# A change to a kernel

A Trainium2 kernel in Tile for eight cores. Each change is traced through the code before it is run; then its result is given, and at the end why.

## The inputs

From the reference program:

~~~python
D_MODEL = 2048
BATCH = 1
SEQ = 256
DEPTH = 1
D_MIX = D_MODEL
ATTN_WIDTH = D_MIX // 2
SSM_WIDTH = D_MIX - ATTN_WIDTH
DIFF_HEAD_DIM = 64
N_DIFF_HEADS = ATTN_WIDTH // (2 * DIFF_HEAD_DIM)
SSM_GROUP = 16
N_SSM_GROUPS = SSM_WIDTH // SSM_GROUP
SSM_STATE = 64
D_FF = ((8 * D_MODEL) // 3 + 255) // 256 * 256
Q_BLOCK = 128
DT_MIN = 1e-3
DT_MAX = 1e-1
LN_EPS = 1e-5
RMS_EPS = 1e-5
DEEPNORM_ALPHA = (2 * DEPTH) ** 0.25
DEEPNORM_BETA = (8 * DEPTH) ** -0.25
FFN_RES_WEIGHT = 0.5
N_SUBLAYERS = 3
IN_COLS = 3 * ATTN_WIDTH + SSM_WIDTH
kernel_name = 'hymba_style_diffattn_s5_macaron_deepnorm_adaln'
~~~

The reference program's inputs, by name, type and shape, before any split over the cores:

~~~text
x: bfloat16 [1, 256, 2048]
c: bfloat16 [1, 2048]
w_cond: bfloat16 [1, 2048, 18432]
b_cond: bfloat16 [1, 18432]
ffn1_w1: bfloat16 [1, 2048, 5632]
ffn1_w3: bfloat16 [1, 2048, 5632]
ffn1_w2: bfloat16 [1, 5632, 2048]
w_in: bfloat16 [1, 2048, 4096]
lambda_q1: bfloat16 [1, 64]
lambda_k1: bfloat16 [1, 64]
lambda_q2: bfloat16 [1, 64]
lambda_k2: bfloat16 [1, 64]
subln_g: bfloat16 [1, 128]
ssm_a_re: bfloat16 [1, 64, 64]
ssm_a_im: bfloat16 [1, 64, 64]
ssm_log_dt: bfloat16 [1, 64]
ssm_b_re: bfloat16 [1, 64, 64, 16]
ssm_b_im: bfloat16 [1, 64, 64, 16]
ssm_c_re: bfloat16 [1, 64, 16, 64]
ssm_c_im: bfloat16 [1, 64, 16, 64]
ssm_d: bfloat16 [1, 1024]
glu_w: bfloat16 [1, 1024, 1024]
glu_b: bfloat16 [1, 1024]
w_out: bfloat16 [1, 2048, 2048]
ffn2_w1: bfloat16 [1, 2048, 5632]
ffn2_w3: bfloat16 [1, 2048, 5632]
ffn2_w2: bfloat16 [1, 5632, 2048]
ln_g: bfloat16 [1, 3, 2048]
ln_b: bfloat16 [1, 3, 2048]
~~~

## The kernel

This version passes the check below. Parts that the changes do not touch are left out, as marked.

~~~python
import math
from concourse import mybir
import concourse.bass as bass
from concourse.masks import make_identity
BF = mybir.dt.bfloat16
F32 = mybir.dt.float32
I32 = mybir.dt.int32
OP = mybir.AluOpType
AF = mybir.ActivationFunctionType
AX = mybir.AxisListType
A8 = ("core_a", "core_b", "hbm")
GROUPS = [list(range(8))]
D = 2048
KC = 16
F = 704
FC = 6
T = 4
NCH = 32
ALPHA = 2.0 ** 0.25
EPS = 1e-5
# ... lines 21 to 48 left out
def bc(ap, axis, n):
    ap = ap.unsqueeze(axis)
    shape = list(ap.shape)
    shape[axis] = n
    return ap.broadcast_to(shape)
def kernel(tc, ins, outs):
    nc = tc.nc
    V, S, PE, G, SY = nc.vector, nc.scalar, nc.tensor, nc.gpsimd, nc.sync
# ... lines 57 to 64 left out
    with ExitStack() as es:
        cst, wts, wrk, psm = [es.enter_context(p) for p in pools]
        def ps(dtype=F32):
            n = 512 if dtype == F32 else 1024
            return psm.tile([128, n], dtype, tag="ps", name="ps")
# ... lines 70 to 80 left out
        def wload(o, i, us):
            inst = SY.dma_start(out=o, in_=i)
# ... lines 83 to 92 left out
        class Exchange:
            count, last = 0, None
            def __init__(self, tile, **kw):
                self.tile, self.kw = tile, kw
                self.cm = tc.collective(replica_groups=GROUPS, shared_outs=[tile[:]], sems=1, stream=Exchange.count % 3)
                Exchange.count += 1
                self.cc = self.cm.__enter__()
            def send(self, inap):
                (r,) = self.cc.sems
                block = nc.cur_bb.bb.instructions
                start = len(block)
                inc = self.cc.remote_dma_broadcast_einops(self.tile[:], inap, remote_sem=r, **self.kw)
                (trigger,) = [x for x in block[start:] if isinstance(x, mybir.InstRemoteDMABroadcastHostgenTriggerAnt)]
                if Exchange.last is not None:
                    tc.add_manual_dep(trigger, Exchange.last.name, mybir.DependencyInfo(
                        mybir.DependencyClass.NoSync, mybir.DependencyReason.DATA), reason="order")
                Exchange.last = trigger
                self.cc.wait_inc(r, inc, acquire=[self.tile[:]])
                self.cm.__exit__(None, None, None)
                return self.tile
        GATHER = "R p f -> S p R f"
        def open_cond(n):
            return Exchange(wrk.tile([128, 8, n], F32, tag="mr", name="mr"), repeat=GATHER)
        def open_rs():
            return Exchange(wrk.tile([128, D], BF, tag="x4", bufs=3, name="rcv"), rearrange="R (S t) d -> S (R t) d")
        def open_u():
            return Exchange(wrk.tile([128, 8, KC * 16], BF, tag="x4", bufs=3, name="uT"), repeat=GATHER)
# ... lines 120 to 126 stand in the diff
        ]
        pending = []
        def open_next():
            if order:
                pending.append(order.pop(0)())
        def exchange(inap):
            open_next()
            return pending.pop().send(inap)
        es.enter_context(tc.manual_schedule(engines={
            mybir.EngineType.PE, mybir.EngineType.Activation, mybir.EngineType.DVE, mybir.EngineType.SP}))
        ident = cst.tile([128, 128], BF, name="ident")
        make_identity(nc, ident[:])
        onesm = cst.tile([128, 128], BF, name="onesm")
        V.memset(onesm[:], 1.0 / D)
        sel = cst.tile([128, 16], BF, name="sel")
        gmask = cst.tile([128, 8], F32, name="gmask")
        with nc.allow_low_precision(reason="0/1 masks"):
            V.tensor_reduce(out=sel[:], in_=ident[:].rearrange("p (r t) -> p t r", r=8), axis=AX.X, op=OP.add)
        V.tensor_reduce(out=gmask[:], in_=ident[:].rearrange("p (g h) -> p g h", g=8), axis=AX.X, op=OP.add)
        cmask = cst.tile([128, 128], BF, name="cmask")
# ... lines 147 to 152 stand in the diff
        V.memset(sgn[0:64, :], 1.0)
        V.memset(sgn[64:128, :], -1.0)
        cT = cst.tile([128, 2], BF, name="cT")
        S.dma_start(out=cT[:], in_=ins["c"][0].rearrange("(k p) -> p k", p=128))
        ldt = cst.tile([128, 8], BF, name="ldt")
        S.dma_start(out=ldt[:], in_=ins["ssm_log_dt"][0].partition_broadcast(128))
        brow = cst.tile([72, 2, 128], BF, name="brow")
        S.dma_start(out=brow[:], in_=ins["b_cond"][0].rearrange("(a q f) -> q a f", a=2, q=72))
        lrow = cst.tile([96, 128], BF, name="lrow")
        S.dma_start(out=lrow[0:48, :], in_=ins["ln_g"][0].rearrange("s (k f) -> (s k) f", f=128))
        S.dma_start(out=lrow[48:96, :], in_=ins["ln_b"][0].rearrange("s (k f) -> (s k) f", f=128))
        prow = cst.tile([8, 2, 128], BF, name="prow")
        G.dma_start(out=prow[:, 0, 0:64], in_=ins["ssm_a_re"][0])
        G.dma_start(out=prow[:, 1, 0:64], in_=ins["ssm_a_im"][0])
        crow = cst.tile([128, 3, 64], BF, name="crow")
        for j, nme in enumerate(("ssm_c_re", "ssm_c_im")):
            G.dma_start(out=crow[:, j, :], in_=ins[nme][0].rearrange("g h n -> (g h) n"))
        BA = cst.tile([128, 8, 16], BF, name="BA")
        BBp = cst.tile([128, 8, 16], BF, name="BBp")
        for lo, nme in ((0, "ssm_b_re"), (64, "ssm_b_im")):
            G.dma_start(out=BA[lo:lo + 64, :, :], in_=ins[nme][0].rearrange("g n h -> n g h"))
        vrow = cst.tile([3, 128], BF, name="vrow")
        for j, nme in enumerate(("ssm_d", "glu_b", "subln_g")):
            G.dma_start(out=vrow[j:j + 1, :], in_=ins[nme][:, :])
        lamr = cst.tile([128, 4, 64], BF, name="lamr")
        for j, nme in enumerate(("lambda_q1", "lambda_k1", "lambda_q2", "lambda_k2")):
            G.dma_start(out=lamr[:, j, :], in_=ins[nme][0].partition_broadcast(128))
        xin = wrk.tile([128, 2, D], BF, tag="b8", bufs=4, name="xin")
        wcv = ins["w_cond"][0].rearrange("(k p) (i c) -> p k i c", p=128, c=D)
        wct = {}
        def load_cond(i):
            for k in range(2):
                wct[i, k] = wts.tile([128, D], BF, tag="wc", bufs=6, name="wct")
# ... lines 186 to 222 left out
        xo = wrk.tile([128, 2, 256], BF, name="xo")
# ... lines 224 to 227 left out
        modv = {}
# ... lines 229 to 252 left out
        class Up:
# ... lines 254 to 258 left out
                self.sil = [wrk.tile([128, n], F32, tag="t1k", bufs=8, name="sil") for _ in range(6)]
            def mm(self, i, kc):
                c = chunks[i]
                lo = 640 if c[0] == "x" else c[1] * 128 + (0 if c[0] == 1 else F + 64)
                PE.matmul(self.acc[i], lhsT=self.w13[kc // 2][:, kc % 2, lo:lo + 128], rhs=self.rhs(kc),
                          start=(kc == 0 and i % self.per == 0), stop=(kc == KC - 1), skip_group_check=True)
            def kcs(self, lo, hi):
                for kc in range(lo, hi):
                    for i in range(11):
                        self.mm(i, kc)
            def tail(self, split):
                acc, sil, hT = self.acc, self.sil, self.hT
                for b in range(0, 11, self.per):
                    part = range(b, min(b + self.per, 11))
                    for i in part:
                        for kc in range(split, KC):
                            self.mm(i, kc)
                    for i in part:
                        c = chunks[i]
                        if c[0] == 1:
                            if c[1] == 0:
                                S.activation(out=sil[5][0:64, :], in_=acc[i][0:64, :], func=AF.Silu)
                            else:
                                S.activation(out=sil[c[1] - 1][64:128, :], in_=acc[i][0:64, :], func=AF.Silu)
                            S.activation(out=sil[c[1]][0:64, :], in_=acc[i][64:128, :], func=AF.Silu)
                        elif c[0] == "x":
                            S.activation(out=sil[4][64:128, :], in_=acc[i][0:64, :], func=AF.Silu)
                            V.tensor_tensor(out=hT[0:64, 5, :], in0=sil[5][0:64, :], in1=acc[i][64:128, :], op=OP.mult)
                        else:
                            V.tensor_tensor(out=hT[:, c[1], :], in0=sil[c[1]][:], in1=acc[i], op=OP.mult)
        def evac(o, i, k):
            if k % 2:
                S.copy(out=o, in_=i)
            else:
                V.tensor_copy(o, i)
        def down(w2, hs, y, stream=0, hooks={}):
            banks = [ps() for _ in range(4)] if stream else None
            def mm(p, fc, nb):
                kk = min(128, F - fc * 128)
                PE.matmul(p[:], lhsT=hs(fc, kk), rhs=w2[fc][:kk, nb * 512:(nb + 1) * 512],
                          start=(fc == 0), stop=(fc == FC - 1))
# ... lines 300 to 302 left out
            for nb in range(4):
                p = banks[nb] if stream else ps()
                for fc in range(stream, FC):
                    mm(p, fc, nb)
                evac(y[:, nb * 512:(nb + 1) * 512], p[:], nb)
                if nb in hooks:
                    hooks[nb]()
        def reduce_scatter(y, stream):
# ... lines 311 to 346 stand in the diff
                return [
                    lambda: V.scalar_tensor_tensor(out=t[:], in0=y[:], scalar=y[:], in1=w[:], op0=OP.mult, op1=OP.mult),
                    lambda: V.scalar_tensor_tensor(out=o, in0=t[:], scalar=1.5, in1=y[:], op0=OP.add, op1=OP.mult),
                ]
            return [
                lambda: V.tensor_scalar(out=y[:].bitcast(I32), in0=v.bitcast(I32), scalar1=-0.5,
                                        scalar2=float(0x5F3759DF), op0=OP.mult, op1=OP.add),
                lambda: V.tensor_scalar(out=w[:], in0=v, scalar1=-0.5, scalar2=None, op0=OP.mult),
            ] + step(y[:]) + step(dst)
        def weave(a, b):
            a, b = list(a), list(b)
            while a or b:
                if a:
                    a.pop(0)()
                if b:
                    b.pop(0)()
        class Ln:
            def __init__(self, s, h, rcv):
                self.s, self.h, self.rcv = s, h, rcv
# ... lines 366 to 430 stand in the diff
        kT = wrk.tile([128, 256], BF, name="kT")
        vv = wrk.tile([128, 2, 128], BF, name="vv")
        chs = wrk.tile([128, 2, 2, 8, NCH + 1], BF, name="chs")
        V.memset(chs[:, 0, :, :, 0:1], 0.0)
        u1, u2, r1, r2, r3 = {}, {}, {}, {}, {}
        mix = {}
        class Mix:
# ... lines 438 to 440 left out
            def proj(self, b, dst, eng, w=0):
                p = ps()
                warm(p, w)
                for kc in range(KC):
                    PE.matmul(p[:, 0:128].rearrange("p (r t) -> p r t", r=8), lhsT=win[b][:, kc, :],
                              rhs=urhs(u1[self.h], kc), start=(kc == 0), stop=(kc == KC - 1))
                if eng is S:
                    S.copy(out=dst, in_=p[:, 0:128])
                else:
                    V.tensor_copy(dst, p[:, 0:128])
            def s_in(self):
                self.sT = wrk.tile([128, 128], BF, tag="sT", bufs=2, name="sT")
                self.proj(3, self.sT[:], S if self.h else V, 0 if self.h else 10)
            def s_in2(self):
                zp = ps()
                self.zv = zp[:].rearrange("p (v g c) -> p v g c", v=2, g=8)
                self.sv = self.sT[:].rearrange("p (c s) -> p c s", s=T)
                for g in range(8):
                    for v in range(2):
                        for s in range(T):
                            PE.matmul(self.zv[:, v, g, :], lhsT=Wm[g // 4][:, g % 4, s, v * 64:v * 64 + 128],
                                      rhs=self.sv[:, :, s], start=(s == 0), stop=(s == T - 1))
                self.yp = ps()
                self.yv = self.yp[:, 0:128].rearrange("p (c s) -> p c s", s=T)
                for k in range(T):
                    PE.matmul(self.yv[:, :, k:T], lhsT=Kz[:, k].rearrange("p g h -> p (g h)"), rhs=self.sv[:, :, 0:T - k],
                              start=(k == 0), stop=False, skip_group_check=True)
            def q(self):
                self.proj(0, qT[:, self.hs], S)
            def k(self):
                self.proj(1, kT[:, self.hs], S)
            def v(self):
                self.vT = wrk.tile([128, 128], BF, tag="vT", bufs=2, name="vT")
                self.proj(2, self.vT[:], S)
            def v2(self):
                p = ps(BF)
                PE.transpose(p[:, 0:128], self.vT[:], ident[:])
                V.tensor_copy(vv[:, self.h, :], p[:, 0:128])
            def rotate(self):
                self.cosv = tab[:, 0, :, self.h * NCH:(self.h + 1) * NCH]
                self.sinv = tab[:, 1, :, self.h * NCH:(self.h + 1) * NCH]
                za = wrk.tile([128, 8, NCH], F32, tag="t1k", bufs=8, name="za")
                zb = wrk.tile([128, 8, NCH], F32, tag="t1k", bufs=8, name="zb")
                rt = lambda t: t[:].rearrange("p g c -> p (g c)")
                self.hq = wrk.tile([128, 8, NCH], F32, tag="hq", bufs=2, name="hq")
                steps = [
                    lambda: V.tensor_tensor(out=za[:], in0=self.zv[:, 0], in1=self.cosv, op=OP.mult),
                    lambda: V.tensor_tensor(out=zb[:], in0=self.zv[:, 1], in1=self.sinv, op=OP.mult),
                    lambda: V.tensor_tensor(out=za[:], in0=za[:], in1=zb[:], op=OP.add),
                    lambda: V.tensor_tensor_scan(out=rt(self.hq), data0=rt(Rt), data1=rt(za), initial=0.0,
                                                 op0=OP.mult, op1=OP.add),
                    lambda: V.tensor_tensor(out=chs[:, self.h, 0, :, 1:NCH + 1], in0=self.hq[:], in1=self.cosv, op=OP.mult),
                    lambda: V.tensor_tensor(out=chs[:, self.h, 1, :, 1:NCH + 1], in0=self.hq[:], in1=self.sinv, op=OP.mult),
                ]
                if self.h == 0:
                    cy = wrk.tile([128, 8, 1], F32, name="cy")
                    self.cy = cy
                    steps += [
                        lambda: V.tensor_tensor(out=cy[:], in0=self.hq[:, :, NCH - 1:NCH], in1=r5[:, T, :].unsqueeze(2), op=OP.mult),
                        lambda: V.tensor_copy(chs[:, 1, :, :, 0:1], chs[:, 0, :, :, NCH:NCH + 1]),
# ... lines 501 to 504 left out
            def s_out(self):
                n = 0
                for v, tabz in ((0, Pz), (1, Qz)):
                    for g in range(8):
                        for s in range(T):
                            n += 1
                            PE.matmul(self.yv[:, :, s], lhsT=tabz[:, s, g * 128:(g + 1) * 128], rhs=chs[:, self.h, v, g, 0:NCH],
                                      start=False, stop=(n == 16 * T), skip_group_check=True)
            def gelu(self):
# ... lines 514 to 516 left out
                S.activation(out=q3[:], in_=ys[:], func=AF.Square)
                V.scalar_tensor_tensor(out=q3[:], in0=q3[:], scalar=1.0 / GA, in1=ys[:], op0=OP.add, op1=OP.mult)
                S.activation(out=q3[:], in_=q3[:], func=AF.Tanh, scale=GA * GB)
                self.g2 = wrk.tile([128, 128], BF, tag="g2", bufs=2, name="g2")
                V.scalar_tensor_tensor(out=self.g2[:], in0=q3[:], scalar=1.0, in1=ys[:], op0=OP.add, op1=OP.mult)
                self.gT = exchange(self.g2[:])
            def scores(self):
                self.kl = (self.h + 1) * 128
                self.nm = wrk.tile([128, 4], F32, tag="nm", bufs=2, name="nm")
                self.ex = wrk.tile([128, 2, 256], BF, tag="t1k", bufs=8, name="ex")
                for c in range(2):
                    p = ps()
                    cs = slice(c * 64, c * 64 + 64)
                    PE.matmul(p[:, 0:self.kl], lhsT=qT[cs, self.hs], rhs=kT[cs, 0:self.kl], start=True, stop=False, skip_group_check=True)
                    PE.matmul(p[:, self.kl - 128:self.kl], lhsT=ident[:], rhs=cmask[:], start=False, stop=True, skip_group_check=True)
                    V.reduce_max(out=self.nm[:, c:c + 1], in_=p[:, 0:self.kl], axis=AX.X)
                    V.tensor_scalar(out=self.nm[:, c:c + 1], in0=self.nm[:, c:c + 1], scalar1=-0.125, scalar2=None, op0=OP.mult)
                    S.activation(out=self.ex[:, c, 0:self.kl], in_=p[:, 0:self.kl], func=AF.Exp, bias=self.nm[:, c:c + 1], scale=0.125,
                                 accum_out=self.nm[:, 2 + c:3 + c])
            def weights(self):
                V.reciprocal(out=self.nm[:, 2:4], in_=self.nm[:, 2:4])
                V.tensor_tensor(out=self.nm[:, 3:4], in0=self.nm[:, 3:4], in1=nlam, op=OP.mult)
                wf = wrk.tile([128, 256], F32, tag="t1k", bufs=8, name="wf")
# ... lines 540 to 543 left out
            def attend_a(self):
                p = ps(BF)
                for kb in range(self.h + 1):
                    PE.transpose(p[:, kb * 128:(kb + 1) * 128], self.wb[:, kb * 128:(kb + 1) * 128], ident[:])
                self.wT = wrk.tile([128, 256], BF, tag="wT", bufs=2, name="wT")
                V.tensor_copy(self.wT[:, 0:self.kl], p[:, 0:self.kl])
            def attend_b(self):
                wT = self.wT
                po = ps()
                for kb in range(self.h + 1):
                    PE.matmul(po[:, 0:128], lhsT=wT[:, kb * 128:(kb + 1) * 128], rhs=vv[:, kb, :], start=(kb == 0), stop=(kb == self.h))
                sq = wrk.tile([128, 128], F32, tag="sq", bufs=2, name="sq")
                ssq = wrk.tile([128, 1], F32, tag="ssq", bufs=2, name="ssq")
                S.activation(out=sq[:], in_=po[:, 0:128], func=AF.Square, accum_out=ssq[:])
                self.on = on = wrk.tile([128, 128], BF, tag="on", bufs=2, name="on")
                return [
                    lambda: V.tensor_scalar(out=ssq[:], in0=ssq[:], scalar1=1.0 / 128, scalar2=EPS, op0=OP.mult, op1=OP.add),
                    *rsqrt1(ssq[:], ssq[:]),
                    lambda: V.tensor_scalar(out=on[:], in0=po[:, 0:128], scalar1=ssq[:], scalar2=None, op0=OP.mult),
                ]
            def attend_c(self):
                on = self.on
                p = ps(BF)
                PE.transpose(p[:, 0:128], on[:], ident[:])
                self.aT = wrk.tile([128, 128], BF, tag="aT", bufs=2, name="aT")
                V.tensor_scalar(out=self.aT[:], in0=p[:, 0:128], scalar1=sbl[:], scalar2=None, op0=OP.mult)
            def glu(self):
                p = ps()
                for r in range(8):
                    PE.matmul(p[:, 0:128], lhsT=gluw[:, r, :], rhs=self.gT[:, r, :], start=(r == 0), stop=(r == 7))
                t2h = wrk.tile([128, 128], F32, tag="t2h", bufs=2, name="t2h")
                S.activation(out=t2h[:], in_=p[:, 0:128], func=AF.Tanh, bias=gbh[:], scale=0.25)
                self.sm = wrk.tile([128, 128], BF, tag="sm", bufs=2, name="sm")
                V.scalar_tensor_tensor(out=self.sm[:], in0=t2h[:], scalar=1.0, in1=self.g2[:], op0=OP.add, op1=OP.mult)
            def outproj(self):
                y = new_y()
                for nb in range(4):
                    p = ps()
                    for a, src in enumerate((self.aT, self.sm)):
                        PE.matmul(p[:], lhsT=src[:], rhs=wo[a][:, nb * 512:(nb + 1) * 512], start=(a == 0), stop=(a == 1))
                    evac(y[:, nb * 512:(nb + 1) * 512], p[:], nb)
                r2[self.h] = reduce_scatter(y, self.h)
        sc = cst.tile([128, 2], BF, name="sc")
        sct = cst.tile([128, 2], F32, name="sct")
        S.activation(out=sct[:], in_=cT[:], func=AF.Tanh, scale=0.5)
        V.tensor_scalar(out=sct[:], in0=sct[:], scalar1=0.5, scalar2=0.5, op0=OP.mult, op1=OP.add)
        V.tensor_tensor(out=sc[:], in0=sct[:], in1=cT[:], op=OP.mult)
# ... lines 591 to 603 stand in the diff
                p = ps(BF)
                pv = p[:, 0:512].rearrange("p (k t) -> p k t", k=4)
                for j in range(4):
                    kc = q * 4 + j
                    PE.transpose(pv[:, j, :], xin[:, h, kc * 128:(kc + 1) * 128], ident[:])
                evac(xT[:, q * 4:q * 4 + 4, h * 128:(h + 1) * 128], pv, q)
# ... lines 610 to 619 left out
        for b in (3, 0, 1, 2):
            t = wts.tile([128, 2, 2 * F], BF, tag="w13", bufs=8, name="win")
            win[b] = t[:].rearrange("p a b -> p (a b)")[:, 0:2048].rearrange("p (k j) -> p k j", k=KC)
# ... lines 623 to 627 left out
        for a in range(2):
            wo.append(wts.tile([128, D], BF, tag="w2", bufs=6, name="wo"))
# ... lines 630 to 634 left out
        ffn2.up(4)
        ffn2.down(4)
        load_cond(8)
        ffn2.up(4)
# ... lines 639 to 649 stand in the diff
        V.tensor_copy(prow[:, :, 64:128], prow[:, :, 0:64])
        V.tensor_copy(crow[:, 2, :], crow[:, 0, :])
        V.tensor_copy(BBp[0:64, :, :], BA[64:128, :, :])
        V.tensor_copy(BBp[64:128, :, :], BA[0:64, :, :])
        p = ps(BF)
        for j in range(2):
            PE.transpose(p[:, j * 8:j * 8 + 8], prow[:, j, :], ident[:8, :8])
        PE.transpose(p[:, 16:19], vrow[:], ident[:3, :3])
        V.tensor_scalar(out=crow[:, 1, :], in0=crow[:, 1, :], scalar1=-1.0, scalar2=None, op0=OP.mult)
        for j in range(2):
            PE.transpose(p[:, 128 + j * 128:256 + j * 128],
                         crow[:].rearrange("p a n -> p (a n)")[:, j * 64:j * 64 + 128], ident[:])
# ... lines 662 to 664 left out
        CAv = CA[:, 0, :].rearrange("p (g h) -> p g h", g=8)
        CBv = CA[:, 1, :].rearrange("p (g h) -> p g h", g=8)
        dcol = vcol[:, 0:1]
        gbh = cst.tile([128, 1], F32, name="gbh")
        V.tensor_scalar(out=gbh[:], in0=vcol[:, 1:2], scalar1=0.5, scalar2=None, op0=OP.mult)
        sbl = cst.tile([128, 1], F32, name="sbl")
        V.tensor_scalar(out=sbl[:], in0=vcol[:, 2:3], scalar1=4.0 * (1.0 - LAMBDA_INIT), scalar2=None, op0=OP.mult)
        cond_fin((0, 1), mr)
        sc1 = cst.tile([128, 16], F32, name="sc1")
        V.tensor_scalar(out=sc1[:], in0=modv[1], scalar1=1.0, scalar2=None, op0=OP.add)
        u0 = wrk.tile([128, KC, 256], BF, tag="b8", bufs=4, name="u0")
        for kc in range(KC):
            if kc % 3 == 2:
                S.activation(out=u0[:, kc, :], in_=xT[:, kc, :], func=AF.Identity,
                             bias=modv[0][:, kc:kc + 1], scale=sc1[:, kc:kc + 1])
            else:
                V.tensor_scalar(out=u0[:, kc, :], in0=xT[:, kc, :], scalar1=sc1[:, kc:kc + 1],
                                scalar2=modv[0][:, kc:kc + 1], op0=OP.mult, op1=OP.add)
# ... lines 683 to 693 stand in the diff
        G.iota(iot[:], pattern=[[1, 64]], base=0, channel_multiplier=0, allow_small_or_imprecise_dtypes=True)
        rho, th, kk_, nu = [small(n, 8) for n in ("rho", "th", "kk", "nu")]
        V.tensor_tensor(out=rho[:], in0=apar[:, 0, :], in1=dt[:], op=OP.mult)
        V.tensor_tensor(out=th[:], in0=apar[:, 1, :], in1=dt[:], op=OP.mult)
        V.tensor_scalar(out=kk_[:], in0=th[:], scalar1=1.0 / (2 * math.pi), scalar2=RND, op0=OP.mult, op1=OP.add)
        V.tensor_scalar(out=kk_[:], in0=kk_[:], scalar1=RND, scalar2=None, op0=OP.subtract)
        C1 = 6.28125
        V.scalar_tensor_tensor(out=th[:], in0=kk_[:], scalar=-C1, in1=th[:], op0=OP.mult, op1=OP.add)
        V.scalar_tensor_tensor(out=th[:], in0=kk_[:], scalar=-(2 * math.pi - C1), in1=th[:], op0=OP.mult, op1=OP.add)
        V.tensor_scalar(out=nu[:], in0=th[:], scalar1=1.0 / (2 * math.pi), scalar2=None, op0=OP.mult)
        def frac(dst, src, shift):
            V.tensor_scalar(out=dst, in0=src, scalar1=shift, scalar2=RND, op0=OP.add, op1=OP.add)
            V.tensor_scalar(out=dst, in0=dst, scalar1=RND, scalar2=None, op0=OP.subtract)
            V.scalar_tensor_tensor(out=dst, in0=src, scalar=shift, in1=dst, op0=OP.add, op1=OP.subtract)
        r5 = small("r5", T + 1, 8)
        V.tensor_tensor(out=r5[:], in0=bc(rho[:], 1, T + 1), in1=bc(iot[:, 0:T + 1], 2, 8), op=OP.mult)
        S.activation(out=r5[:], in_=r5[:], func=AF.Exp)
        tn = small("tn", 8)
        S.activation(out=tn[:], in_=rho[:], func=AF.Tanh, scale=0.5)
        x5 = small("x5", T + 1, 8)
        V.tensor_tensor(out=x5[:], in0=bc(nu[:], 1, T + 1), in1=bc(iot[:, 0:T + 1], 2, 8), op=OP.mult)
# ... lines 715 to 717 left out
        S.activation(out=cs5[:], in_=cs5[:], func=AF.Sin, scale=TWO_PI)
        sh = small("sh", 8)
        S.activation(out=sh[:], in_=nu[:], func=AF.Sin, scale=TWO_PI / 2)
        lr, li, sli = [small(n, T + 1, 8) for n in ("lr", "li", "sli")]
        V.tensor_tensor(out=lr[:], in0=r5[:], in1=cs5[:, 0], op=OP.mult)
        V.tensor_tensor(out=li[:], in0=r5[:], in1=cs5[:, 1], op=OP.mult)
        V.tensor_scalar(out=sli[:], in0=li[:], scalar1=sgn[:], scalar2=None, op0=OP.mult)
        em1, nr, ni, t1, t2, den = [small(n, 8) for n in ("em1", "nr", "ni", "t1", "t2", "den")]
        V.tensor_scalar(out=t1[:], in0=tn[:], scalar1=-1.0, scalar2=1.0, op0=OP.mult, op1=OP.add)
        V.reciprocal(out=t1[:], in_=t1[:])
        V.scalar_tensor_tensor(out=em1[:], in0=tn[:], scalar=2.0, in1=t1[:], op0=OP.mult, op1=OP.mult)
        V.tensor_tensor(out=t2[:], in0=sh[:], in1=sh[:], op=OP.mult)
        V.tensor_tensor(out=nr[:], in0=em1[:], in1=cs5[:, 0, 1, :], op=OP.mult)
        V.scalar_tensor_tensor(out=nr[:], in0=t2[:], scalar=-2.0, in1=nr[:], op0=OP.mult, op1=OP.add)
        V.scalar_tensor_tensor(out=ni[:], in0=em1[:], scalar=1.0, in1=cs5[:, 1, 1, :], op0=OP.add, op1=OP.mult)
        ar, ai = apar[:, 0, :], apar[:, 1, :]
        V.tensor_tensor(out=den[:], in0=ar, in1=ar, op=OP.mult)
        V.tensor_tensor(out=t1[:], in0=ai, in1=ai, op=OP.mult)
        V.tensor_tensor(out=den[:], in0=den[:], in1=t1[:], op=OP.add)
        V.reciprocal(out=den[:], in_=den[:])
        cr, ci = small("cr", 8), small("ci", 8)
        def cross(dst, a, b, c_, d_, op):
# ... lines 740 to 742 left out
            V.tensor_tensor(out=dst, in0=t1[:], in1=den[:], op=OP.mult)
        cross(cr[:], nr[:], ar, ni[:], ai, OP.add)
        cross(ci[:], ni[:], ar, nr[:], ai, OP.subtract)
        er, ei, t4 = small("er", T, 8), small("ei", T, 8), small("t4", T, 8)
        V.tensor_tensor(out=er[:], in0=lr[:, 0:T], in1=bc(cr[:], 1, T), op=OP.mult)
        V.tensor_tensor(out=t4[:], in0=li[:, 0:T], in1=bc(ci[:], 1, T), op=OP.mult)
        V.tensor_tensor(out=er[:], in0=er[:], in1=t4[:], op=OP.subtract)
        V.tensor_tensor(out=ei[:], in0=lr[:, 0:T], in1=bc(ci[:], 1, T), op=OP.mult)
        V.tensor_tensor(out=t4[:], in0=li[:, 0:T], in1=bc(cr[:], 1, T), op=OP.mult)
        V.tensor_tensor(out=ei[:], in0=ei[:], in1=t4[:], op=OP.add)
        V.tensor_scalar(out=ei[:], in0=ei[:], scalar1=sgn[:], scalar2=-1.0, op0=OP.mult, op1=OP.mult)
        def combine(dst, a, av, b, bv, n, op):
            f1 = wrk.tile([128, T + 1, 8, 16], F32, tag="ysb", bufs=2, name="f1")
            f2 = wrk.tile([128, T + 1, 8, 16], F32, tag="ysb", bufs=2, name="f2")
            V.tensor_tensor(out=f1[:, 0:n], in0=bc(a, 3, 16), in1=bc(av, 1, n), op=OP.mult)
            V.tensor_tensor(out=f2[:, 0:n], in0=bc(b, 3, 16), in1=bc(bv, 1, n), op=OP.mult)
            V.tensor_tensor(out=dst.rearrange("p k g h -> p (k g h)"),
                            in0=f1[:, 0:n].rearrange("p k g h -> p (k g h)"),
                            in1=f2[:, 0:n].rearrange("p k g h -> p (k g h)"), op=op)
        Wal = wrk.tile([128, T, 8, 16], BF, name="Wal")
        combine(Wal[:], er[:], BA[:], ei[:], BBp[:], T, OP.add)
        Pal = wrk.tile([128, T + 1, 8, 16], BF, name="Pal")
        combine(Pal[:], lr[:], CAv, sli[:], CBv, T + 1, OP.add)
        Pz = wrk.tile([128, T, 1024], BF, tag="b8", bufs=4, name="Pz")
        Qz = wrk.tile([128, T, 1024], BF, tag="b8", bufs=4, name="Qz")
        Bx = wrk.tile([128, 1024], BF, tag="gT", bufs=2, name="Bx")
        S.copy(out=Bx[:], in_=zero[:].broadcast_to([128, 1024]))
        def spread(eng, dst, src):
            eng.tensor_copy(dst[:, 0:1008].rearrange("p (g x) -> p g x", x=144)[:, :, 0:16], src[:, 0:7, :])
            eng.tensor_copy(dst[:, 1008:1024], src[:, 7, :])
        spread(V, Bx[:], Wal[:, 0])
        for t in (Pz, Qz):
            S.copy(out=t[:].rearrange("p s x -> p (s x)"), in_=zero[:].broadcast_to([128, T * 1024]))
        Qal = wrk.tile([128, T, 8, 16], BF, name="Qal")
        combine(Qal[:], lr[:, 1:T + 1], CBv, sli[:, 1:T + 1], CAv, T, OP.subtract)
        Rt = wrk.tile([128, 8, NCH], F32, name="Rt")
        V.tensor_copy(Rt[:], bc(r5[:, T, :], 2, NCH))
        V.memset(Rt[:, :, 0:1], 0.0)
        Kz = wrk.tile([128, T, 8, 16], BF, name="Kz")
        p = ps()
        pv = p[:].rearrange("p (g k h) -> p g k h", g=8, k=T)
        for g in range(8):
            PE.matmul(pv[:, g], lhsT=Bx[:, g * 128:(g + 1) * 128], rhs=Pal[:, 0:T, g, :], start=True, stop=True)
        Wt = wrk.tile([128, T, 192], BF, tag="gT", bufs=2, name="Wt")
        p = ps(BF)
        for k in range(T):
            PE.transpose(p[:, k * 128:(k + 1) * 128], Wal[:, k].rearrange("p g h -> p (g h)"), ident[:])
# ... lines 790 to 796 left out
        V.tensor_scalar(out=th[:], in0=nu[:], scalar1=float(T), scalar2=None, op0=OP.mult)
        frac(n4[:], th[:], 0.0)
        xt = wrk.tile([128, 8, 64], F32, tag="ysb", bufs=2, name="xt")
        V.tensor_tensor(out=xt[:], in0=bc(n4[:], 2, 64), in1=bc(iot[:], 1, 8), op=OP.mult)
        frac(tab[:, 0], xt[:], 0.25)
        frac(tab[:, 1], xt[:], 0.0)
        for s in range(T):
            spread(G, Pz[:, s, :], Pal[:, s + 1])
            spread(G, Qz[:, s, :], Qal[:, s])
# ... lines 806 to 810 left out
        S.activation(out=tab[:], in_=tab[:], func=AF.Sin, scale=TWO_PI)
        V.tensor_scalar(out=tab[:, 1], in0=tab[:, 1], scalar1=sgn[:], scalar2=None, op0=OP.mult)
# ... lines 813 to 815 left out
        lm = cst.tile([128, 2, 64], F32, name="lm")
        ls = cst.tile([128, 4], F32, name="ls")
        lv = lamr[:].rearrange("p (a b) n -> p a b n", b=2)
        V.tensor_tensor(out=lm[:], in0=lv[:, :, 0, :], in1=lv[:, :, 1, :], op=OP.mult)
        V.tensor_reduce(out=ls[:, 0:2], in_=lm[:], axis=AX.X, op=OP.add)
# ... lines 821 to 835 stand in the diff
        lb.stats(w=10)
        u1[1] = lb.send()
        A, B = mix[0], mix[1] = Mix(0), Mix(1)
        A.s_in()
        V.tensor_tensor(out=ls[:, 2:3], in0=ls[:, 1:2], in1=ls[:, 0:1], op=OP.subtract)
        V.tensor_scalar(out=ls[:, 3:4], in0=ls[:, 2:3], scalar1=-LAMBDA_INIT, scalar2=None, op0=OP.add)
        nlam = ls[:, 3:4]
        la.residual()
# ... lines 844 to 846 left out
        weave(A.rotate(), [])
# ... lines 848 to 858 left out
        weave(ab, B.rotate())
        B.q()
        mp = cond_mm((5, 6, 7))
        mr = cond_ex((5, 6, 7), mp, "m")
        A.glu()
        A.attend_c()
# ... lines 865 to 873 stand in the diff
        la.sums()
# ... lines 875 to 884 stand in the diff
        h2 = [wrk.tile([128, FC, 256], BF, tag="hT", bufs=2, name="hT") for _ in range(2)]
        warm(ps(), 8)
        ua = Up(ffn2.w13, lambda kc: urhs(u2[0], kc), 128, h2[0][:, :, 0:128])
# ... lines 888 to 892 left out
        lb.rcv = r2[1]
# ... lines 894 to 897 left out
        lb.stats(w=0)
        u2[1] = lb.send()
        mr = cond_ex((8,), mp, "m")
        ua.tail(12)
        la.residual()
        lb.residual()
        la, lb = Ln(2, 0, None), Ln(2, 1, None)
        y = new_y()
# ... lines 906 to 914 stand in the diff
        la.stats(w=0)
        ub_.kcs(9, 12)
        ub_.tail(12)
        y = new_y()
        down(ffn2.w2, lambda fc, kk: h2[1][:kk, fc, 0:128], y, stream=4, hooks={0: la.finish})
        lb.rcv = reduce_scatter(y, 1)
        lb.sums(14)
        lb.resid()
        lb.stats()
        lb.finish()
~~~

## The check

Each version is built for the chip and then run in the instruction-level simulator with its race detector on. The run must end, and the outputs must be finite and agree with the reference within bounds. A version can fail by a data race, a semaphore race, a deadlock, NaN or inf, wrong values, a read of memory that it has not written, or a refusal by the build. The simulator fills memory that was never written with NaN and refuses most reads of bytes that still belong to an earlier tile. Tile gives a tile its slot at its first write; tiles of one tag take their slots in the order in which the code first writes them, while other ready work may be reordered; a deadlock over slots is found when the kernel is built.

## Change 1, to the kernel above

~~~diff
--- before.py
+++ after.py
@@ -120,7 +120,7 @@
         def open_g():
             return Exchange(wrk.tile([128, 8, 128], BF, tag="gT", bufs=2, name="gT"), repeat=GATHER)
         def open_out():
-            return Exchange(wrk.tile([128, D], BF, tag="x4", bufs=3, name="fr"), repeat="R t d -> S (R t) d")
+            return Exchange(wrk.tile([128, 8, 256], BF, tag="x4", bufs=3, name="fr"), repeat=GATHER)
         order = [
             lambda: open_cond(32), open_rs, lambda: open_cond(48), open_rs, open_u, open_u, open_g, lambda: open_cond(48),
             open_rs, open_g, open_u, open_rs, open_u, lambda: open_cond(16), open_rs, open_out, open_rs, open_out,
@@ -147,6 +147,14 @@
         G.memset(cmask[:], 0.0)
         G.affine_select(out=cmask[:], in_=cmask[:], compare_op=OP.is_ge, fill=NEG, base=0,
                         pattern=[[-1, 128]], channel_multiplier=1)
+        selz = cst.tile([128, 135], BF, name="selz")
+        V.memset(selz[:], 0.0)
+        V.tensor_copy(selz[:, 7:135].rearrange("p (t j) -> p t j", j=8)[:, :, 0], sel[:])
+        blk = cst.tile([128, 128], F32, name="blk")
+        selt = cst.tile([128, 16], F32, name="selt")
+        V.tensor_reduce(out=selt[:], in_=ident[:].rearrange("p (t j) -> p t j", j=8), axis=AX.X, op=OP.add)
+        V.tensor_scalar(out=blk[:].rearrange("p (t j) -> p t j", j=8), in0=bc(selt[:], 2, 8), scalar1=1.0 / D,
+                        scalar2=None, op0=OP.mult)
         zero = cst.tile([128, 1], BF, name="zero")
         V.memset(zero[:], 0.0)
         sgn = cst.tile([128, 1], F32, name="sgn")
@@ -311,36 +319,35 @@
             return exchange(y[:])
         def new_y():
             return wrk.tile([128, D], BF, tag="ysb", bufs=2, name="ysb")
-        def lnconst(name):
-            return cst.tile([128, 16], F32, name=name)
         def ln_g(s):
             return lnT[:, s * 16:(s + 1) * 16]
         def ln_b(s):
             return lnT[:, 48 + s * 16:48 + (s + 1) * 16]
-        gfac, Gm, Bm, gA, bA = {}, {}, {}, {}, {}
-        def make_gate(s, i, f):
-            gfac[s] = lnconst("gf%d" % s)
-            V.tensor_scalar(out=gfac[s][:], in0=modv[i], scalar1=1.0, scalar2=f, op0=OP.add, op1=OP.mult)
-        def make_mod(s, sh, scl):
-            sp1 = lnconst("sp1_%d" % s)
-            V.tensor_scalar(out=sp1[:], in0=modv[scl], scalar1=1.0, scalar2=None, op0=OP.add)
-            Gm[s], Bm[s], gA[s], bA[s] = [lnconst(x + str(s)) for x in ("Gm", "Bm", "gA", "bA")]
-            V.tensor_tensor(out=Gm[s][:], in0=ln_g(s), in1=sp1[:], op=OP.mult)
-            V.tensor_tensor(out=Bm[s][:], in0=ln_b(s), in1=sp1[:], op=OP.mult)
-            V.tensor_tensor(out=Bm[s][:], in0=Bm[s][:], in1=modv[sh], op=OP.add)
-            V.tensor_scalar(out=gA[s][:], in0=ln_g(s), scalar1=ALPHA, scalar2=None, op0=OP.mult)
-            V.tensor_scalar(out=bA[s][:], in0=ln_b(s), scalar1=ALPHA, scalar2=None, op0=OP.mult)
-        def rsqrt(dst, v, n):
-            y = wrk.tile([128, 16], F32, tag="rs", bufs=4, name="rsy")[:, 0:n]
-            t = wrk.tile([128, 16], F32, tag="rs", bufs=4, name="rst")[:, 0:n]
-            w = wrk.tile([128, 16], F32, tag="rs", bufs=4, name="rsw")[:, 0:n]
-            V.tensor_scalar(out=y.bitcast(I32), in0=v.bitcast(I32), scalar1=-0.5, scalar2=float(0x5F3759DF),
-                            op0=OP.mult, op1=OP.add)
-            V.tensor_scalar(out=w, in0=v, scalar1=-0.5, scalar2=None, op0=OP.mult)
-            for it in range(2):
-                V.tensor_tensor(out=t, in0=y, in1=y, op=OP.mult)
-                V.tensor_tensor(out=t, in0=t, in1=w, op=OP.mult)
-                V.scalar_tensor_tensor(out=(dst if it == 1 else y), in0=t, scalar=1.5, in1=y, op0=OP.add, op1=OP.mult)
+        tok = {}
+        def tok_vec(s, i, f, sh=None, scl=None):
+            n = 1 if sh is None else 3
+            gb = wrk.tile([128, 3, 16], BF, tag="gb", bufs=1, name="gb")
+            V.tensor_scalar(out=gb[:, 0, :], in0=modv[i], scalar1=1.0, scalar2=f, op0=OP.add, op1=OP.mult)
+            if n == 3:
+                t = wrk.tile([128, 16], F32, tag="gbt", bufs=1, name="gbt")
+                V.scalar_tensor_tensor(out=gb[:, 1, :], in0=modv[scl], scalar=1.0, in1=ln_g(s), op0=OP.add, op1=OP.mult)
+                V.scalar_tensor_tensor(out=t[:], in0=modv[scl], scalar=1.0, in1=ln_b(s), op0=OP.add, op1=OP.mult)
+                V.tensor_tensor(out=gb[:, 2, :], in0=t[:], in1=modv[sh], op=OP.add)
+            tok[s] = gb, n
+        def to_rows(p, col, src):
+            for q in range(2):
+                PE.transpose(p[:, col + q * 128:col + (q + 1) * 128],
+                             bc(src.rearrange("p (j q) -> p q j", q=2)[:, q, :], 1, 16), ident[:])
+        def tok_rows(s):
+            gb, n = tok[s]
+            p = ps(BF)
+            for a in range(n):
+                to_rows(p, a * 256, gb[:, a, :])
+            tk = wrk.tile([128, 3, 256], BF, tag="tok", bufs=1, name="tok")
+            S.copy(out=tk[:, 0, :], in_=p[:, 0:256])
+            if n == 3:
+                S.copy(out=tk[:, 1:3, :].rearrange("p a f -> p (a f)"), in_=p[:, 256:768])
+            tok[s] = tk
         def rsqrt1(dst, v):
             y, t, w = [wrk.tile([128, 1], F32, tag="r1", bufs=6, name="r1") for _ in range(3)]
             def step(o):
@@ -366,65 +373,59 @@
             def sums(self, w=0):
                 hp = ps()
                 warm(hp, w)
-                for kc in range(KC):
-                    PE.matmul(hp[:, kc * 16:kc * 16 + 16], lhsT=self.rcv[:, kc * 128:(kc + 1) * 128], rhs=sel[:],
-                              start=True, stop=True)
+                for j in range(8):
+                    PE.matmul(hp[:, 0:256], lhsT=selz[:, 7 - j:135 - j], rhs=self.rcv[:, j * 256:(j + 1) * 256],
+                              start=(j == 0), stop=(j == 7))
                 self.hp = hp
             def resid(self):
-                hp = self.hp
-                z = wrk.tile([128, KC, 16], F32, tag="t1k", bufs=8, name="z")
-                V.tensor_tensor(out=z[:], in0=hp[:, 0:256].rearrange("p (k t) -> p k t", t=16),
-                                in1=bc(gfac[self.s][:], 2, 16), op=OP.mult)
-                V.tensor_tensor(out=z[:], in0=z[:], in1=xa[self.h][:], op=OP.add)
-                self.z = z
-                self.zz = wrk.tile([128, KC, 2, 16], BF, tag="t1k", bufs=8, name="zz")
-                S.activation(out=self.zz[:, :, 1, :], in_=z[:], func=AF.Square)
-                V.tensor_copy(self.zz[:, :, 0, :], z[:])
-            def stats(self, meanwhile=None, w=6):
+                s = self.s
+                z = wrk.tile([128, 256], F32, tag="t1k", bufs=8, name="z")
+                st = wrk.tile([128, 2], F32, tag="st", bufs=2, name="st")
+                V.tensor_tensor(out=z[:], in0=self.hp[:, 0:256], in1=tok[s][:, 0, :], op=OP.mult)
+                V.scalar_tensor_tensor(out=z[:], in0=xa[self.h], scalar=ALPHA, in1=z[:], op0=OP.mult, op1=OP.add,
+                                       accum_out=st[:, 0:1])
+                zz = wrk.tile([128, 256], BF, tag="zz", bufs=1, name="zz")
+                S.activation(out=zz[:], in_=z[:], func=AF.Square, accum_out=st[:, 1:2])
+                zg = wrk.tile([128, 256], F32, tag="t1k", bufs=8, name="zg")
+                V.tensor_tensor(out=zg[:], in0=z[:], in1=(lnr[:, 2, :] if s == 2 else tok[s][:, 1, :]), op=OP.mult)
+                self.z, self.zg, self.st = z, zg, st
+            def stats(self, w=6):
+                s = self.s
                 sp = ps()
                 warm(sp, w)
-                for kc in range(KC):
-                    PE.matmul(sp[:, 0:32], lhsT=onesm[:], rhs=self.zz[:, kc, :, :].rearrange("p a t -> p (a t)"),
-                              start=(kc == 0), stop=(kc == KC - 1))
-                if meanwhile:
-                    meanwhile()
-                st = wrk.tile([128, 3, 16], F32, tag="st", bufs=2, name="st")
-                z, g = self.z, (ln_g(2) if self.s == 2 else Gm[self.s][:])
-                V.tensor_copy(st[:, 0:2, :].rearrange("p a t -> p (a t)"), sp[:, 0:32])
-                mean, var = st[:, 0, :], st[:, 1, :]
-                V.tensor_tensor(out=st[:, 2, :], in0=mean, in1=mean, op=OP.mult)
-                V.tensor_tensor(out=z[:], in0=z[:], in1=bc(mean, 1, KC), op=OP.subtract)
-                V.tensor_tensor(out=var, in0=var, in1=st[:, 2, :], op=OP.subtract)
-                zg = wrk.tile([128, KC, 16], F32, tag="t1k", bufs=8, name="zg")
-                V.tensor_tensor(out=zg[:], in0=z[:], in1=bc(g, 2, 16), op=OP.mult)
-                V.tensor_scalar(out=var, in0=var, scalar1=0.0, scalar2=EPS, op0=OP.max, op1=OP.add)
-                rsqrt(var, var, 16)
-                V.tensor_tensor(out=zg[:], in0=zg[:], in1=bc(var, 1, KC), op=OP.mult)
-                self.zg, self.st = zg, st
+                PE.matmul(sp[:, 0:2], lhsT=blk[:], rhs=self.st[:], start=True, stop=True)
+                m, v, r, nmr = [wrk.tile([128, k], F32, tag="lv%d" % i, bufs=2, name="lv") for i, k in enumerate((2, 1, 1, 1))]
+                V.tensor_copy(m[:], sp[:, 0:2])
+                V.scalar_tensor_tensor(out=v[:], in0=m[:, 0:1], scalar=m[:, 0:1], in1=m[:, 1:2], op0=OP.mult,
+                                       op1=OP.subtract, reverse1=True)
+                V.tensor_scalar(out=v[:], in0=v[:], scalar1=0.0, scalar2=EPS, op0=OP.max, op1=OP.add)
+                weave(rsqrt1(r[:], v[:]), [])
+                V.tensor_scalar(out=nmr[:], in0=m[:, 0:1], scalar1=r[:], scalar2=-1.0, op0=OP.mult, op1=OP.mult)
+                o = wrk.tile([128, 256], F32, tag="t1k", bufs=8, name="o")
+                self.o = wrk.tile([128, 256], BF, tag="ob", bufs=2, name="ob")
+                g, b = (lnr[:, 2, :], lnr[:, 5, :]) if s == 2 else (tok[s][:, 1, :], tok[s][:, 2, :])
+                V.scalar_tensor_tensor(out=o[:], in0=g, scalar=nmr[:], in1=b, op0=OP.mult, op1=OP.add)
+                V.scalar_tensor_tensor(out=self.o[:], in0=self.zg[:], scalar=r[:], in1=o[:], op0=OP.mult, op1=OP.add)
+                self.r, self.nmr = r, nmr
             def send(self):
-                s, h, z = self.s, self.h, self.z
+                p = ps(BF)
+                for q in range(2):
+                    PE.transpose(p[:, q * 128:(q + 1) * 128], self.o[:, q * 128:(q + 1) * 128], ident[:])
                 ub = wrk.tile([128, KC, 16], BF, tag="ub", bufs=2, name="ub")
-                V.tensor_tensor(out=ub[:], in0=self.zg[:], in1=bc(Bm[s][:], 2, 16), op=OP.add)
+                V.tensor_copy(ub[:].rearrange("p (j q) t -> p q t j", q=2),
+                              p[:, 0:256].rearrange("p (q t j) -> p q t j", q=2, j=8))
                 return exchange(ub[:].rearrange("p k t -> p (k t)"))
             def residual(self):
-                s, h, z = self.s, self.h, self.z
-                x2 = wrk.tile([128, KC, 16], F32, tag="xa%d" % h, bufs=2, name="xa")
-                V.tensor_tensor(out=x2[:], in0=z[:], in1=bc(self.st[:, 1, :], 1, KC), op=OP.mult)
-                V.tensor_tensor(out=x2[:], in0=x2[:], in1=bc(gA[s][:], 2, 16), op=OP.mult)
-                V.tensor_tensor(out=x2[:], in0=x2[:], in1=bc(bA[s][:], 2, 16), op=OP.add)
-                xa[h] = x2
+                s, h = self.s, self.h
+                x2 = wrk.tile([128, 256], F32, tag="xa%d" % h, bufs=1, name="xa")
+                V.tensor_scalar(out=x2[:], in0=self.z[:], scalar1=self.r[:], scalar2=self.nmr[:], op0=OP.mult, op1=OP.add)
+                V.tensor_tensor(out=x2[:], in0=x2[:], in1=lnr[:, s, :], op=OP.mult)
+                V.tensor_tensor(out=x2[:], in0=x2[:], in1=lnr[:, 3 + s, :], op=OP.add)
+                xa[h] = x2[:]
             def finish(self):
                 h = self.h
-                ub = wrk.tile([128, KC, 16], BF, tag="ub", bufs=2, name="ub")
-                V.tensor_tensor(out=ub[:], in0=self.zg[:], in1=bc(ln_b(2), 2, 16), op=OP.add)
-                fin = wrk.tile([16, D], BF, tag="ysb", bufs=2, name="fin")
-                for half in range(2):
-                    p = ps(BF)
-                    for k in range(8):
-                        PE.transpose(p[0:16, k * 128:(k + 1) * 128], ub[:, half * 8 + k, :], ident[:])
-                    evac(fin[:, half * 1024:(half + 1) * 1024], p[0:16, :], half)
-                fr = exchange(fin[:])
-                SY.dma_start(out=out[0, h * 128:(h + 1) * 128, :], in_=fr[:])
+                fr = exchange(self.o[:])
+                SY.dma_start(out=out[0, h * 128:(h + 1) * 128, :].rearrange("(r t) (j f) -> (t j) r f", r=8, j=8), in_=fr[:])
         def urhs(uT, kc):
             return uT[:, :, kc * 16:(kc + 1) * 16]
         qT = wrk.tile([128, 256], BF, name="qT")
@@ -591,13 +592,19 @@
         dt = cst.tile([128, 8], F32, name="dt")
         S.activation(out=dt[:], in_=ldt[:], func=AF.Exp)
         bT = cst.tile([128, 144], F32, name="bT")
-        lnT = cst.tile([128, 96], F32, name="lnT")
+        lnT = cst.tile([128, 96], BF, name="lnT")
         pt = ps(BF)
         for a in range(2):
             PE.transpose(pt[:, a * 72:(a + 1) * 72], brow[:, a, :], ident[:72, :72])
         PE.transpose(pt[:, 144:240], lrow[:], ident[:96, :96])
         V.tensor_copy(bT[:], pt[:, 0:144])
         V.tensor_copy(lnT[:], pt[:, 144:240])
+        lnr = cst.tile([128, 6, 256], BF, name="lnr")
+        for half in range(2):
+            pt = ps(BF)
+            for a in range(3):
+                to_rows(pt, a * 256, lnT[:, (half * 3 + a) * 16:(half * 3 + a + 1) * 16])
+            S.copy(out=lnr[:, half * 3:half * 3 + 3, :].rearrange("p a f -> p (a f)"), in_=pt[:, 0:768])
         xT = wrk.tile([128, KC, 256], BF, tag="b8", bufs=4, name="xT")
         def transpose_x(h):
             for q in range(4):
@@ -639,11 +646,7 @@
         ffn2.down(2)
         transpose_x(0)
         transpose_x(1)
-        xa = {}
-        pxa = ps(BF)
-        for h in range(2):
-            for q in range(2):
-                PE.transpose(pxa[:, (2 * h + q) * 128:(2 * h + q + 1) * 128], xo[:, h, q * 128:(q + 1) * 128], ident[:])
+        xa = {h: xo[:, h, :] for h in range(2)}
         apar = cst.tile([128, 2, 8], F32, name="apar")
         vcol = cst.tile([128, 3], F32, name="vcol")
         CA = cst.tile([128, 2, 128], BF, name="CA")
@@ -683,11 +686,6 @@
         h1 = wrk.tile([128, FC, 256], BF, tag="hT", bufs=2, name="hT")
         up1 = Up(ffn1.w13, lambda kc: u0[:, kc, :], 256, h1)
         up1.kcs(0, 12)
-        for h in range(2):
-            xa[h] = wrk.tile([128, KC, 16], F32, tag="xa%d" % h, bufs=2, name="xa")
-            V.tensor_scalar(out=xa[h][:].rearrange("p (j q) t -> p q t j", q=2),
-                            in0=pxa[:, h * 256:(h + 1) * 256].rearrange("p (q t j) -> p q t j", q=2, j=8),
-                            scalar1=ALPHA, scalar2=None, op0=OP.mult)
         def small(name, *shape):
             return cst.tile([128, *shape], F32, name=name)
         iot = cst.tile([128, 64], F32, name="iot")
@@ -821,15 +819,16 @@
         la, lb = Ln(0, 0, r1[0]), Ln(0, 1, None)
         def fin234():
             cond_fin((2, 3, 4), mr)
-            make_gate(0, 2, 0.5)
+            tok_vec(0, 2, 0.5, 3, 4)
         def start_la():
+            tok_rows(0)
             la.sums()
             la.resid()
         y = new_y()
         down(ffn1.w2, lambda fc, kk: h1[:kk, fc, 128:256], y, hooks={1: fin234, 3: start_la})
         lb.rcv = reduce_scatter(y, 1)
         S.activation(out=ls[:, 0:2], in_=ls[:, 0:2], func=AF.Exp)
-        la.stats(lambda: make_mod(0, 3, 4))
+        la.stats()
         u1[0] = la.send()
         lb.sums(10)
         lb.resid()
@@ -865,9 +864,9 @@
         A.outproj()
         B.k()
         cond_fin((5, 6, 7), mr)
-        make_gate(1, 5, 0.25)
-        make_mod(1, 6, 7)
+        tok_vec(1, 5, 0.25, 6, 7)
         B.s_out()
+        tok_rows(1)
         B.gelu()
         B.v()
         la, lb = Ln(1, 0, r2[0]), Ln(1, 1, None)
@@ -875,10 +874,10 @@
         la.resid()
         B.scores()
         la.stats(w=0)
-        u2[0] = la.send()
         B.weights()
         B.v2()
         B.attend_a()
+        u2[0] = la.send()
         B.glu()
         bb = B.attend_b()
         weave(bb, [])
@@ -906,9 +905,10 @@
         down(ffn2.w2, lambda fc, kk: h2[0][:kk, fc, 0:128], y, stream=4)
         la.rcv = reduce_scatter(y, 0)
         cond_fin((8,), mr)
-        make_gate(2, 8, 0.5)
+        tok_vec(2, 8, 0.5)
         ub_ = Up(ffn2.w13, lambda kc: urhs(u2[1], kc), 128, h2[1][:, :, 0:128])
         ub_.kcs(0, 6)
+        tok_rows(2)
         la.sums()
         la.resid()
         ub_.kcs(6, 9)
~~~

### Trace

**1. The diff, hunk by hunk.**
- `open_out`: tile `[128, 8, 256]` with `GATHER` in tag `x4`.
- Constants: new `selz`, `blk`, `selt`.
- Helpers: `make_gate`, `make_mod` and `rsqrt` go; `tok_vec`, `to_rows` and `tok_rows` come, with tags `gb`, `gbt`, `tok` (one slot each).
- `Ln`: rows become (t j), 16 tokens by 8 chunks of 256. Tags `t1k`, `st`, `zz`, `lv0`..`lv3`, `ob`, `ub`, `xa0/1`.
- `lnT` becomes BF; `lnr` `[128, 6, 256]` is new.
- `pxa` goes and `xa` starts as views of `xo`.
- Call sites: `tok_vec`/`tok_rows` three times; `u2[0] = la.send()` moves behind `B.attend_a()`.

**2. `open_out` and the output DMA.** Does the store put rows where the old one did? `fr` holds `fr[p, R, f]`, with p = t*8+j. The target is `"(r t) (j f) -> (t j) r f"`: t has stride 2048, j stride 256 with count 8, and 8*256 = 2048, so (t j) merges to one dimension of step 256, count 128. The row is R*16+t, as in the old `"R t d -> S (R t) d"`. The slot stays 4096 bytes, and the source `[128, 256]` with `GATHER` has the same shape that `open_u` already takes. Closed.

**3. `selz` and `sums`.** `sel[p, t]` is 1 where p%16 = t. `selz[:, 7+8t] = sel[:, t]`, with zeros elsewhere from the memset.
- j=0: `lhsT=selz[:, 7:135]`; column m hits 7+8t when m = 8t, output row (t, 0).
- j=3: `selz[:, 4:132]`, m = 8t+3.
- j=7: `selz[:, 0:128]`, m = 8t+7; the highest column needed is 7+120 = 127, inside.

Each j writes zeros on the other rows, so eight accumulating matmuls with start only at j=0 fill `hp[:, 0:256]`: 1 KiB, one bank. An odd column start is 2-byte aligned, which the Trainium skill's SBUF page permits for bf16. Closed.

**4. `blk` and the statistics.** `selt[p, t]` is 1 where p//8 = t, so `blk` is 1/D inside each token's 8 rows. `sp[:, 0:2]` is mean and E[z²] on all 8 rows, since 8*256 = D. Both operands are F32, and fp32 operands are allowed for a matmul. Mean times mean, then `op1=OP.subtract, reverse1=True`, reads as E[z²] minus mean². Its reversal keyword has no other use in the printed code; its meaning rests on the name.

**5. `accum_out` on the Vector stt.** Is `st` read before writing? `st[:, 0:1]` is the accumulator output of the second `z` instruction, `st[:, 1:2]` that of ACT's Square. Both columns are written in `resid` before the matmul in `stats`, under the same tile. The accumulator is F32. `op1` is add, so sum is the natural reading; the Trainium skill describes accumulator outputs but not this instruction's seeding.

**6. `to_rows`.** The input is `src "p (j q) -> p q j"[:, q, :]`, broadcast to `[128, 16, 8]`, hence column t*8+j holds `src[f, 2j+q]`. Transposed, row (t j), column q*128+f is feature j*256+q*128+f: the layout of `z`. The operand is a 3-D AP with a zero step in a later dimension; partitions still come from dim 0. Would the builder demand a 2-D `in_`? All other printed transposes give two dimensions; no printed line settles a refusal. The dtype is BF in, out and identity: this is why `lnT` and `gb` became BF. The output is a contiguous run of 128 at even offsets. Three vectors fill 768 BF columns, 1536 bytes of a 2 KiB bank. Unproven rather than wrong.

**7. `lnr` indices.** half 0 gives `lnT` blocks 0..2 (g of s=0,1,2), half 1 blocks 3..5 (b). `lnr[:, s]` and `lnr[:, 3 + s]`, and 2 and 5 for the last LN, match. All six blocks are written before use.

**8. Arithmetic of `resid`, `stats`, `residual`.** z = hp*gate + ALPHA*xa; formerly ALPHA sat in `gA`, `bA` and the first `xa`. `nmr = -mean*r`. Then o = g*nmr + b and `self.o = z*g*r + o` = g(z−mean)r + b. For s<2, `gb` carries (1+scl)*ln_g and (1+scl)*ln_b + sh, the old `Gm`, `Bm`. `residual` gives (z−mean)r*g + b. All agree.

**9. `xa` from `xo`.** The deleted copy read the transposed `xo` as `"p (q t j)"`, so `xo`'s rows are already (t j) and its columns q*128+f. A direct view is the same data. `xo` has its own tag with one tile, so nothing visible recycles it.

**10. `send`.** `p[f, q*128+t*8+j]` goes to `ub[f, 2j+q, t]`: three free dimensions, PSUM read by DVE into SBUF. `urhs` takes `uT[:, :, kc*16:(kc+1)*16]`, the same content as before. Closed by `"p (j q) t -> p q t j"`.

**11. Slots in `t1k` (8).** Could six `sil` tiles and live `Ln` tiles exceed eight? LN1: `ua.tail(12)` runs before `la.residual()` and `lb.residual()`, so two `z` live; `zg` and `o` had their last reads inside `stats`. 2+6 = 8, fits. LN2: `la.resid` and `la.stats` come before `ub_.tail(12)`; no later read of `z` or `zg` exists for s=2, since `finish` reads only `self.o`. Fits.

**12. One-slot tags.** `tok[0]` is last read by `lb.stats(w=10)` of LN0, before `tok_rows(1)`. `tok[1]` is last read by LN1's `lb.stats(w=0)`, before `tok_rows(2)`. `gb` is read by `tok_rows(s)` before the next `tok_vec`. The third call has n=1, so only `gb[:, 0]` is transposed and only `tok[:, 0]` read; no unwritten bytes. `xa0` of LN1 is first written after LN1's `resid` read the old one. `zz` has no reader. `r` and `nmr`, two slots each, serve la and lb until both `residual` calls; `ob` likewise until `send` or `finish`. No cycle.

**13. The moved send.** Does it disturb the list `order`? Between the old place and the new stand `B.weights`, `B.v2`, `B.attend_a`, none with an exchange. B.gelu took `open_g`, la.send takes `open_u`, B's outproj the next `open_rs`. Order kept. On PE, the new transposes of `self.o` wait for DVE's `stats`, already issued ahead of `B.weights`.

**14. PSUM banks.** `pxa` frees a bank formerly held through `up1.kcs`. New uses (`tok_rows`, `lnr`, `send`) are evacuated by the very next copies. At LN2, `ub_` holds 11*128 columns, three banks, plus one for `tok_rows` and one for `hp`. The pool depth is left out, but demand there is modest and `finish` no longer needs a bank.

**15. Operands and space.** DVE's `z` reads one PSUM input, `hp`. `scalar1=self.r`, `scalar2=self.nmr` are both F32 `[P, 1]`. SBUF growth: lnr 3072, tok 1536, ob 1024, zz 512, blk 512 and small tiles, against 2048 from `xa` and about 1 KiB of constants; roughly 4 KiB net. The total cannot be formed, with allocations left out.

**16. Weighing.** No wrong index, unwritten read or slot cycle was found. What remains is acceptance by the build: the broadcast 3-D transpose input, `reverse1` and `accum_out` on the stt. The riskiest new access is the one-slot `tok`, closed by LN1's `lb.stats(w=0)` standing before `tok_rows(2)`. The forecast is a pass, with a refusal as the main alternative.

Verdict before the run: it passes the check (chance of passing: 76 in 100).

### Result

The version was refused by the build.

~~~text
AssertionError: matmul: the stationary operand (lhsT) lowers to [[96, 128], [0, 16], [2, 8]], which must be a [K, M] pattern with exactly one free dimension (got 3 dims including the partition dim); slice or rearrange lhsT so its free dims merge (the compiler back end: "RHS AP can only have one free dimension")
~~~

## Trying a fix

The message names a stationary operand `[[96, 128], [0, 16], [2, 8]]`. A row of 96 elements is `lnT`, so the call is the `to_rows` inside the `lnr` loop: the rearrange "p (j q) -> p q j" leaves step 2 with count 8, and `bc(..., 1, 16)` adds step 0 with count 16. These two dimensions cannot merge, while `PE.transpose` passes its input as `lhsT`, which may have one free dimension. Step 6 of the trace raised this and left it open. The change's `to_rows` set it off, and `tok_rows` would repeat it on `gb`. A repair has to supply 128 columns that merge into one free dimension, in the order (t j). Writing the repeated vector into SBUF inside `to_rows` serves both callers. Tag `zz` already has a slot of 512 bytes, exactly 2*128 bf16 values. The other printed transposes of the change take plain slices.

~~~diff
--- before.py
+++ after.py
@@ -336,7 +336,9 @@
             tok[s] = gb, n
         def to_rows(p, col, src):
+            rep = wrk.tile([128, 2, 16, 8], BF, tag="zz", bufs=1, name="rep")
+            V.tensor_copy(rep[:], bc(src.rearrange("p (j q) -> p q j", q=2), 2, 16))
             for q in range(2):
                 PE.transpose(p[:, col + q * 128:col + (q + 1) * 128],
-                             bc(src.rearrange("p (j q) -> p q j", q=2)[:, q, :], 1, 16), ident[:])
+                             rep[:, q].rearrange("p t j -> p (t j)"), ident[:])
         def tok_rows(s):
             gb, n = tok[s]
~~~

Each transpose now reads 128 adjacent bf16 columns, and `rep` holds the same values that the broadcast view named. The single `zz` slot is rewritten only after the two transposes of the previous vector, which are issued earlier, so no cycle arises, and no space is added. The copy has three free dimensions, no more than the printed `combine` uses. The main risk is a hidden refusal of `reverse1` or `accum_out` on `scalar_tensor_tensor`, or an SBUF total that is too large. Chance of passing: 70 in 100.

The patched version was refused by the build.

~~~text
ValueError: Not enough space for pool "wrk" with 103.5 kb per partition, max_allocated=0 in MemoryType.SB. There was 101.34375 kb per partition left
Pool allocated at kernel.py:66
~~~

### A second try, on top of the first

The first fault is gone: the matmul refusal no longer shows, and another one that it hid does. The first patch added no tag. Pool `wrk` wants 103.5 kb per partition and 101.34375 kb are left, so 2.15625 kb, or 2208 bytes, are missing. In `wrk` the change added `tok` (3*256*2 = 1536), `ob` (1024), `zz` (512), `gb` (96), `gbt` (64) and the small `lv0`..`lv3` (two slots each); in `cst` it added `lnr` (3072), `blk` (512), `selz` and `selt`. Step 15 estimated growth but could not form the total. Short-lived tiles need no tag of their own: `zz`, `rep`, `gb`, `gbt` and `selt` fit `t1k`. `tok` fits a 2048-byte `gT` slot, since `tok[0]` ends before `A.gelu` and A's `gT` ends in `A.glu`, before `tok_rows(1)`. That gives 2208 bytes from `wrk` and 64 from `cst`.

~~~diff
--- before.py
+++ after.py
@@ -152,5 +152,5 @@
         V.tensor_copy(selz[:, 7:135].rearrange("p (t j) -> p t j", j=8)[:, :, 0], sel[:])
         blk = cst.tile([128, 128], F32, name="blk")
-        selt = cst.tile([128, 16], F32, name="selt")
+        selt = wrk.tile([128, 16], F32, tag="t1k", bufs=8, name="selt")
         V.tensor_reduce(out=selt[:], in_=ident[:].rearrange("p (t j) -> p t j", j=8), axis=AX.X, op=OP.add)
         V.tensor_scalar(out=blk[:].rearrange("p (t j) -> p t j", j=8), in0=bc(selt[:], 2, 8), scalar1=1.0 / D,
@@ -327,8 +327,8 @@
         def tok_vec(s, i, f, sh=None, scl=None):
             n = 1 if sh is None else 3
-            gb = wrk.tile([128, 3, 16], BF, tag="gb", bufs=1, name="gb")
+            gb = wrk.tile([128, 3, 16], BF, tag="t1k", bufs=8, name="gb")
             V.tensor_scalar(out=gb[:, 0, :], in0=modv[i], scalar1=1.0, scalar2=f, op0=OP.add, op1=OP.mult)
             if n == 3:
-                t = wrk.tile([128, 16], F32, tag="gbt", bufs=1, name="gbt")
+                t = wrk.tile([128, 16], F32, tag="t1k", bufs=8, name="gbt")
                 V.scalar_tensor_tensor(out=gb[:, 1, :], in0=modv[scl], scalar=1.0, in1=ln_g(s), op0=OP.add, op1=OP.mult)
                 V.scalar_tensor_tensor(out=t[:], in0=modv[scl], scalar=1.0, in1=ln_b(s), op0=OP.add, op1=OP.mult)
@@ -336,5 +336,5 @@
             tok[s] = gb, n
         def to_rows(p, col, src):
-            rep = wrk.tile([128, 2, 16, 8], BF, tag="zz", bufs=1, name="rep")
+            rep = wrk.tile([128, 2, 16, 8], BF, tag="t1k", bufs=8, name="rep")
             V.tensor_copy(rep[:], bc(src.rearrange("p (j q) -> p q j", q=2), 2, 16))
             for q in range(2):
@@ -346,5 +346,5 @@
             for a in range(n):
                 to_rows(p, a * 256, gb[:, a, :])
-            tk = wrk.tile([128, 3, 256], BF, tag="tok", bufs=1, name="tok")
+            tk = wrk.tile([128, 3, 256], BF, tag="gT", bufs=2, name="tok")
             S.copy(out=tk[:, 0, :], in_=p[:, 0:256])
             if n == 3:
@@ -387,5 +387,5 @@
                 V.scalar_tensor_tensor(out=z[:], in0=xa[self.h], scalar=ALPHA, in1=z[:], op0=OP.mult, op1=OP.add,
                                        accum_out=st[:, 0:1])
-                zz = wrk.tile([128, 256], BF, tag="zz", bufs=1, name="zz")
+                zz = wrk.tile([128, 256], BF, tag="t1k", bufs=8, name="zz")
                 S.activation(out=zz[:], in_=z[:], func=AF.Square, accum_out=st[:, 1:2])
                 zg = wrk.tile([128, 256], F32, tag="t1k", bufs=8, name="zg")
~~~

The removed tags give back 512 + 1536 + 96 + 64 = 2208 bytes, exactly the gap, and `selt` leaves 64 bytes to spare. In `gT`, `tok[1]` and B's `gT` fill two slots. In `t1k` the new tiles end before the six `sil` tiles are written, so the peak of eight stays. Left-out users of both tags could still tighten the count. A hidden refusal of `reverse1` or of the accumulator output remains the larger risk. Chance of passing: 66 in 100.

The patched version passed the check.

The patched version passed, so both faults are gone for the check; it was not run on a chip. The patch cures them, and the row layout, `lnr` and all call sites stay. `tok` gives up its own slot and now shares two with the gathers. That `tok[0]` ends before `A.gelu` follows from printed lines, though that call is not printed: `lb.stats(w=10)` stands before the line that creates `A`. The try's sentence that the new `t1k` tiles end before the `sil` tiles are written does not cover `up1`: the first `gb` and `gbt`, and the first layer norm's `rep` and `zz`, come after its `sil` tiles, which are done when `down` reads `h1`. Space beyond the 64 bytes is not shown.

## Why change 1 failed

A matmul's stationary operand must be a `[K, M]` pattern with one free dimension; the rule is the message's. It speaks of lhsT because a transpose is a matmul: the Trainium skill's TensorE page gives `out = in.T @ identity` and `lhsT.T @ rhs`, so the data is the stationary operand. Before the change, the printed transposes took plain slices or views whose free dimensions merge.

The second rule is that each pool must fit into what is left of SBUF when it is allocated. A tag counts its slots at the size of its largest tile, for as long as its pool is open (here the whole kernel), however short its tiles live. A smaller tile under an existing tag therefore adds no space, and it can be placed if its lifetime fits that tag's slots.

On a chip. The build refuses this version, so no program exists and nothing reaches a chip.

The trace in hindsight. Step 6 reached the exact line and asked "Would the builder demand a 2-D `in_`?", then ended "Unproven rather than wrong". It never wrote out the input's step and count pairs, nor asked which matmul operand the input becomes. "Partitions still come from dim 0" is true and does not answer that.

The printed code held the evidence. In `s_in2` one call flattens its stationary operand, `lhsT=Kz[:, k].rearrange("p g h -> p (g h)")`, while its output and `rhs=self.sv[:, :, 0:T - k]` keep several free dimensions. The `Wal[:, k]` and `crow` transposes flatten their inputs likewise. That contrast marked the broadcast input as the likely refusal.

Step 15 found a net growth in SBUF and said that the total could not be formed; step 16 then left space out of what remained open. The printed lines could not decide it, but they did show tags, `t1k` and `gT`, with room for the small tiles.

Step 16 put the transpose input beside `reverse1` and `accum_out`. The patched version leaves those two unchanged and passed, so the build accepts them and the outputs agree within bounds. Steps 3 and 10 hold.

To carry over. When a broadcast or strided view is passed to a TensorE transpose, write out its [step, count] pairs: the transposed data is the stationary operand, and its free dimensions must merge into one, though the moving operand's need not in this code. When a change adds tags and the space total cannot be formed, keep the growth as an open risk, and look for existing tags that can hold the short-lived tiles.
